# A change to a kernel

A Trainium2 kernel in raw Bass. Each change is traced through the code before it is run; then its result is given, and at the end why.

## The inputs

From the reference program:

~~~python
D_MODEL = 1024
BATCH = 1
SEQ = 256
DEPTH = 2
N_MEM = 256
EPS = 1e-6
Q_BLOCK = 128
FFN_DIM = 2816
A_HEADS = 4
A_Q_LORA = 384
A_KV_LORA = 256
A_NOPE = 128
A_ROPE = 64
A_V = 128
ROPE_BASE = 10000.0
B_HEADS = 4
B_HEAD_DIM = 128
B_WIDTH = B_HEADS * B_HEAD_DIM
B_CONV = 4
B_CHUNK = 128
C_HEADS = 8
C_Q_LORA = 384
C_KV_LORA = 256
C_NOPE = 128
C_V = 128
IDX_HEADS = 8
IDX_DIM = 64
TOPK_MAX = 256
X_HEADS = 4
X_HEAD_DIM = 128
AB_IN = A_Q_LORA + A_KV_LORA + A_ROPE + 3 * B_WIDTH
AB_SPLITS = (A_Q_LORA, A_Q_LORA + A_KV_LORA, A_Q_LORA + A_KV_LORA + A_ROPE,
             A_Q_LORA + A_KV_LORA + A_ROPE + B_WIDTH, A_Q_LORA + A_KV_LORA + A_ROPE + 2 * B_WIDTH)
AB_MIX = A_HEADS * A_V + B_WIDTH
C_IN = C_Q_LORA + C_KV_LORA + IDX_HEADS * IDX_DIM + IDX_DIM + IDX_HEADS
C_SPLITS = (C_Q_LORA, C_Q_LORA + C_KV_LORA, C_Q_LORA + C_KV_LORA + IDX_HEADS * IDX_DIM,
            C_Q_LORA + C_KV_LORA + IDX_HEADS * IDX_DIM + IDX_DIM)
N_EVEN = (DEPTH + 1) // 2
~~~

The reference program's inputs, by name, type and shape:

~~~text
x: float32 [1, 256, 1024]
mem: float32 [1, 256, 1024]
positions: int32 [1, 256]
norm_g: float32 [2, 8, 1024]
mem_norm_g: float32 [2, 1024]
ffn_w_gate: float32 [2, 2, 1024, 2816]
ffn_w_up: float32 [2, 2, 1024, 2816]
ffn_w_down: float32 [2, 2, 2816, 1024]
xa_wq: float32 [2, 1024, 512]
xa_wk: float32 [2, 1024, 512]
xa_wv: float32 [2, 1024, 512]
xa_wo: float32 [2, 512, 1024]
ab_w_in: float32 [1, 1024, 2240]
ab_w_out: float32 [1, 1024, 1024]
mla_cq_g: float32 [1, 384]
mla_ckv_g: float32 [1, 256]
mla_w_uq: float32 [1, 384, 768]
mla_w_ukv: float32 [1, 256, 1024]
ml_conv_w: float32 [1, 4, 512]
ml_conv_b: float32 [1, 512]
ml_wq: float32 [1, 4, 128, 128]
ml_wk: float32 [1, 4, 128, 128]
ml_w_gates: float32 [1, 1536, 8]
ml_b_gates: float32 [1, 8]
ml_gn_g: float32 [1, 512]
ml_skip: float32 [1, 512]
c_w_in: float32 [1, 1024, 1224]
c_w_out: float32 [1, 1024, 1024]
c_cq_g: float32 [1, 384]
c_ckv_g: float32 [1, 256]
c_w_uq: float32 [1, 384, 1024]
c_w_uk: float32 [1, 8, 256, 128]
c_w_uv: float32 [1, 8, 256, 128]
~~~

## The kernel

This version passes the check below. Parts that the changes do not touch are left out, as marked.

~~~python
import numpy as np
import concourse.bass as bass
from concourse import mybir
from contextlib import ExitStack
F32, F32R, I32 = mybir.dt.float32, mybir.dt.float32r, mybir.dt.int32
ALU, ACT, AX = mybir.AluOpType, mybir.ActivationFunctionType, mybir.AxisListType
P = 128
TOK, D, L = 256, 1024, 2
NT, KT = TOK // P, D // P
FF = 2816
PAIRS = FF // (2 * P)
EPS = 1e-6
HD = 128
ROPE, HALF = 64, 32
QL, KVL = 384, 256
# ... lines 16 to 23 left out
RAWS = 2
BANKS = 4
# ... lines 26 to 29 left out
def weight_chunks(A):
# ... lines 31 to 33 left out
    def add(name, *parts, split=True, down=False):
        out.append((name, parts, split, down))
    def fill(s):
        if s in FILL:
            n, l, i = FILL[s][1], int(FILL[s][2]), int(FILL[s][4])
            add(FILL[s], cols(A[f'xa_w{n}'][l], 256 * i, 256 * (i + 1)))
    def ffn(s):
# ... lines 41 to 43 left out
        def up(p):
            add(f"G{s}.{p}", cols(g, 2 * P * p, 2 * P * (p + 1)))
            add(f"U{s}.{p}", cols(u, 2 * P * p, 2 * P * (p + 1)))
        up(0)
        for p in range(PAIRS):
            if p + 1 < PAIRS:
                up(p + 1)
            add(f"D{s}.{p}", d[2 * P * p:2 * P * (p + 1)].rearrange("(k p) n -> p k n", p=P), down=True)
    def rows(name, w):
        for i in range(w.shape[0] // (2 * P)):
            add(f"{name}.{i}", w[2 * P * i:2 * P * (i + 1)].rearrange("(k p) n -> p k n", p=P), down=True)
    def cross(l, s):
        fill(s)
        for name in [f"xq{l}.0", f"xq{l}.1"] + XA_FILL[l]:
            i = int(name[4])
            add(name, cols(A[f'xa_w{name[1]}'][l], 256 * i, 256 * (i + 1)))
# ... lines 60 to 63 left out
    for name, c0, c1 in AB_COLS[:7]:
        add(name, cols(w, c0, c1))
    for i in range(2):
        add(f"uq.{i}", cols(A['mla_w_uq'][0], 384 * i, 384 * (i + 1)), split=False)
    add("ukv", cols(A['mla_w_ukv'][0], 0, 1024), split=False)
    add("mwq", A['ml_wq'][0].rearrange("h p n -> p h n"), split=False)
    add("mwk", A['ml_wk'][0].rearrange("h p n -> p h n"), split=False)
    for name, c0, c1 in AB_COLS[7:]:
        add(name, cols(w, c0, c1))
# ... lines 73 to 77 left out
    for name, *parts in C_COLS:
        add(name, *[cols(A['c_w_in'][0], c0, c1) for c0, c1 in parts])
    for i in range(2):
        add(f"cuq.{i}", cols(A['c_w_uq'][0], 512 * i, 512 * (i + 1)), split=False)
    for n in ("uk", "uv"):
        for i in range(2):
            add(f"c{n}_{i}", A[f'c_w_{n}'][0, 4 * i:4 * (i + 1)].rearrange("h (k p) n -> p (h k) n", p=P), split=False)
# ... lines 85 to 88 left out
AB_COLS = [("ab.0", 0, 256), ("ab.1", 256, 512), ("ab.2", 448, 704), ("xm.0", 704, 960), ("xm.1", 960, 1216),
# ... lines 90 to 92 left out
UNITS = [("mla", t, i) for t in range(NT) for i in range(2)]
# ... lines 94 to 105 left out
def bank_uses():
    out = []
    def fill(s):
        if s in FILL:
# ... lines 110 to 116 stand in the diff
        u = units_of(f"xa{l}")
        fill(s)
        xv = XA_FILL[l]
        out.extend([f"xq{l}.0", f"xq{l}.1", f"score{u[0]}", f"score{u[1]}", xv[0], f"score{u[2]}", f"pT{u[0]}"] +
# ... lines 121 to 125 left out
    names("ab.0 ab.1 ab.2 xm.0 xm.1 vm.0 vm.1 cqT.0 cqT.1 ckvT uqn.0 uqr.0 uqn.1 uqr.1 kT.0 kT.1 v.0 v.1 "
# ... lines 127 to 134 left out
    out.extend(f"rel{t}.{i}" for t in range(NT) for i in range(4))
    out.extend(f"cuq.{i}.{j}" for i in range(2) for j in range(2))
    out.extend(f"cuk.{i}" for i in range(4))
    out.extend(f"cuv.{i}.{t}" for i in range(2) for t in range(NT))
    us = units_of("dsa")
    out.extend(f"score{u}" for u in us[:2])
# ... lines 141 to 153 left out
FFNS = {0: 0, 3: 1, 4: 2, 7: 3}
RAW_INPUT = (0, 2, 3, 4, 5, 6, 7)
CROSSES = (2, 6)
LAST_USE = {"uq.0": "uqr.0", "uq.1": "uqr.1", "ukv": "v.1", "mwq": "mq.1", "mwk": "ktok", "cuq.0": "cuq.0.1",
            "cuq.1": "cuq.1.1", "cuk_0": "cuk.1", "cuk_1": "cuk.3", "cuv_0": "cuv.0.1",
            "cuv_1": "cuv.1.1"}
def build(nc, A, out):
    ctx = ExitStack()
    with ctx:
        def sb(name, shape, dt=F32):
            return ctx.enter_context(nc.sbuf_tensor(name, shape, dt))
        def sem(name):
            return ctx.enter_context(nc.semaphore(name))
        raw = sb("raw", [P, RAWS, CH])
# ... lines 168 to 175 stand in the diff
        QT = sb("QT", [P, 8, TOK])
        KTs = sb("KTs", [P, 8, TOK])
        V = sb("V", [P, 2, NT, 512])
        XK = sb("XK", [P, 4, TOK])
        XV = sb("XV", [P, NT, 512])
        work = sb("work", [P, 3200])
# ... lines 182 to 214 left out
        U = len(UNITS)
        nmax = sb("nmax", [P, U, 2])
        esum = sb("esum", [P, U, 2])
        einv = sb("einv", [P, U, 2])
# ... lines 219 to 223 left out
        y = psum[:, 0:4, :].rearrange("p (t a) n -> p t (a n)", t=NT)
        xn = QT[:, :, :].rearrange("p a b -> p (a b)").rearrange("p (t n) -> p t n", t=NT)
        stage = KTs[:, :, :].rearrange("p a b -> p (a b)").rearrange("p (t n) -> p t n", t=NT)
        Vf = V[:, :, :, :].rearrange("p a b c -> p (a b c)")
# ... lines 228 to 233 stand in the diff
        pT = work[:, 2048:3072].rearrange("p (a h k n) -> p a h k n", a=2, h=2, k=2)
        grow, prow = work[:, 2048:2048 + P], work[0:64, 2304:2304 + P]
        rin = work[:, 0:640].rearrange("p (t h n) -> p t h n", t=NT, h=5)
        rout = work[:, 640:1664].rearrange("p (t h n) -> p t h n", t=NT, h=8)
        rtmp = work[:, 1664:2304].rearrange("p (a t h n) -> p a t h n", a=2, t=NT, h=5)
# ... lines 239 to 242 left out
        rbc = latf[:, TOK:2 * TOK]
# ... lines 244 to 264 left out
        C = {c[0]: n for n, c in enumerate(chunks)}
        n_split, n_down, seen_s, seen_d = [], [], 0, 1
        for _, _, split, down in chunks:
            seen_s, seen_d = seen_s + split, seen_d + down
# ... lines 269 to 272 left out
        assert len(T) == len(tickets)
# ... lines 274 to 277 left out
            squares[n] = total
        raw_full = [sem(f"raw_full{i}") for i in range(RAWS)]
        split_hi = sem("split_hi")
        split_lo = sem("split_lo")
# ... lines 282 to 287 stand in the diff
        square_done = [sem(f"square_done{t}") for t in range(NT)]
        rstd_done = [sem(f"rstd_done{t}") for t in range(NT)]
        xn_done = [sem(f"xn_done{t}") for t in range(NT)]
        y0_full, y1_half = sem("y0_full"), sem("y1_half")
# ... lines 292 to 317 left out
        og_done = sem("og_done")
        out_f, out_hi = sem("out_f"), sem("out_hi")
        ki_done, rel_done, rel_used = sem("ki_done"), sem("rel_done"), sem("rel_used")
        act_chain, dve_chain, pool_chain = sem("act_chain"), sem("dve_chain"), sem("pool_chain")
# ... lines 322 to 336 stand in the diff
        def full(name):
            n = T[name]
            return bank_full[n % BANKS], n // BANKS + 1
        def size(c):
# ... lines 341 to 345 left out
            landings.append(count[c % RAWS])
        def landed(c, i=0):
            return raw_full[c % RAWS], landings[c] + 16 * (3 * TURN // RAWS) * i
        def used(c):
# ... lines 350 to 356 stand in the diff
            c = (s // 4 * 8 + 2 * (s % 4)) * KT + k
            return gcol[:, c:c + 1]
        CW, CB, GN, SK, CQ, CKV, CCQ, CCKV, MG = 0, 16, 20, 24, 28, 31, 33, 36, 38
        NP = MG + L * KT
        def mem_gain(name, k):
            c = MG + int(name[2]) * KT + k
# ... lines 363 to 367 left out
        def later(pair, step, i):
            return pair[0], pair[1] + step * i
        block = ctx.enter_context(nc.Block())
        @block.sync
        def _(sp):
# ... lines 373 to 375 left out
            def load_parameters():
# ... lines 377 to 384 left out
                assert r == NP
            def slot_free(c, i=0):
                if c < RAWS:
                    return
                if chunks[c - RAWS][2]:
                    sp.wait_ge(split_lo, n_split[c - RAWS] + 3 * TURN * i)
                else:
                    sp.wait_ge(*used(c - RAWS))
            def load(c, src=None, i=0):
                slot_free(c, i)
                k, n = size(c)
                dst = raw[:, c % RAWS, 0:k * n].rearrange("p (k n) -> p k n", k=k)
                n0 = 0
                for part in (chunks[c][1] if src is None else [src]):
                    n1 = n0 + part.shape[2]
                    sp.dma_start(dst[:, :, n0:n1], part).then_inc(raw_full[c % RAWS], 16)
                    n0 = n1
            def load_ffn(s):
                l, j = s // 4, (s % 4) // 2
                g, u, d = A['ffn_w_gate'][l, j], A['ffn_w_up'][l, j], A['ffn_w_down'][l, j]
                c0 = C[f"G{s}.0"]
                c1 = c0 + 2 + 3 * PEEL
# ... lines 407 to 411 left out
                with sp.Fori(0, TURNS) as i:
                    for q in range(TURN):
                        c, p = c1 + 3 * q, PEEL + q
                        up = [w[:, bass.ds(i * (TURN * 2 * P) + 2 * P * (p + 1), 2 * P)]
# ... lines 416 to 418 left out
                        load(c + 2, d[bass.ds(i * (TURN * 2 * P) + 2 * P * p, 2 * P), :]
                             .rearrange("(k p) n -> p k n", p=P), i)
                for c in range(c1 + 3 * TURN * TURNS, c0 + 3 * PAIRS):
                    load(c)
            c = 0
            while c < len(chunks):
                if chunks[c][0][0] == "G":
                    load_ffn(int(chunks[c][0][1:].split(".")[0]))
                    c += 3 * PAIRS
# ... lines 428 to 435 left out
        def _(pool):
# ... lines 437 to 441 left out
            def load_gain(s):
                row = A['norm_g'][s // 4, 2 * (s % 4) + 1:2 * (s % 4) + 2, :]
                pool.dma_start(gain_row[:, :], row.to_broadcast([P, D])).then_inc(gain_full, 16)
# ... lines 445 to 448 left out
            def rms(name, t):
# ... lines 450 to 452 left out
                f = 4.0 if post and sub in FFNS else float(HD) if name[:3] == "pre" and sub in CROSSES else 1.0
                eps = (eps_in[:, sub, t:t + 1] if post and sub in FFNS
                       else eps_in[:, 5, t:t + 1] if name in ("ccq", "cckv") else f * EPS)
                f /= NORM_WIDTH.get(name, D)
                if post:
                    pool.wait_ge(square_done[t], squares[name] - 1)
                    link(pool.tensor_scalar(part[:, n, t:t + 1], ss[:, n, t, 0:1], f, eps, ALU.mult, ALU.add))
                    eps = part[:, n, t:t + 1]
                pool.wait_ge(square_done[t], squares[name])
                link(pool.tensor_scalar(ms[:, n, t:t + 1], ss[:, n, t, post:post + 1], f, eps, ALU.mult, ALU.add))
                pool.tensor_tensor(rstd[:, n, t:t + 1], ms[:, n, t:t + 1], minus_half[:, 0:1], ALU.pow)\
                    .then_inc(rstd_done[t], 1)
                if name[:3] == "pre" and (sub in FFNS or sub == 5):
                    link(pool.tensor_scalar(eps_in[:, sub, t:t + 1], ms[:, n, t:t + 1],
                                            (4.0 if sub in FFNS else 1.0) * EPS, 0.0, ALU.mult, ALU.add))
# ... lines 468 to 471 left out
            with nc.allow_non_contiguous_dma(reason="256 positions, 96 gate rows"):
# ... lines 473 to 475 left out
            pool.dma_start(b_gates[:, :], A['ml_b_gates'].to_broadcast([P, 8])).then_inc(gates_load, 16)
# ... lines 477 to 514 left out
        def _(pe):
            order = iter(tickets)
            def take(name, i=0):
                n = T[name]
                if isinstance(i, int):
# ... lines 520 to 526 stand in the diff
            def ready(name):
                pe.wait_ge(*freed[name])
            def weights(c, i=0):
                k, n = size(c)
                if chunks[c][2]:
                    pe.wait_ge(split_lo, n_split[c] + 3 * TURN * i)
                    return [w[:, c % RING, 0:k * n].rearrange("p (k n) -> p k n", k=k) for w in (w_hi, w_lo)]
                pe.wait_ge(*landed(c))
                return raw[:, c % RAWS, 0:k * n].rearrange("p (k n) -> p k n", k=k)
            def input_ready(s, t, half):
                pe.wait_ge(input_done[t], 2 * s + half + 1)
            def feature_terms(o, hi, lo, a_hi, a_lo, j, gate=None):
                for k in range(KT):
                    if gate is not None and k % 4 == 0:
                        for t in range(NT):
                            input_ready(gate, t, k // 4)
                    wh, wl = hi[:, k, P * j:P * (j + 1)], lo[:, k, P * j:P * (j + 1)]
                    nc.tensor.matmul(o, wh, a_hi[:, k, :], start=(k == 0), stop=False)
                    nc.tensor.matmul(o, wh, a_lo[:, k, :], start=False, stop=False)
                    last = nc.tensor.matmul(o, wl, a_hi[:, k, :], start=False, stop=(k == KT - 1))
                return last
            def token_terms(o, hi, lo, a_hi, a_lo, t, gate=None):
                for k in range(KT):
                    if gate is not None and k % 4 == 0:
                        input_ready(gate, t, k // 4)
                    ah, al = a_hi[:, k, P * t:P * (t + 1)], a_lo[:, k, P * t:P * (t + 1)]
                    nc.tensor.matmul(o, ah, hi[:, k, :], start=(k == 0), stop=False)
                    nc.tensor.matmul(o, ah, lo[:, k, :], start=False, stop=False)
                    last = nc.tensor.matmul(o, al, hi[:, k, :], start=False, stop=(k == KT - 1))
                return last
            def feature_major(name, a_hi, a_lo, i=0, gate=None):
                hi, lo = weights(C[name], i)
                out_ = take(name, i)
                for j in range(2):
# ... lines 561 to 566 stand in the diff
                out_ = take(name)
                for t in range(NT):
                    last = token_terms(out_[:, 256 * t:256 * t + n], hi, lo, a_hi, a_lo, t)
                filled(name, last)
            def fill(s, half, out_=None):
# ... lines 572 to 574 left out
                if half == 0:
                    pe.wait_ge(mem_split, 4)
                    out_ = take(name)
                hi, lo = weights(C[name])
                terms = feature_terms if name[1] == "k" else token_terms
                last = terms(out_[:, TOK * half:TOK * (half + 1)], hi, lo, m_hi, m_lo, half)
                if half:
                    filled(name, last)
                return out_
            def begin(s, out_=None):
                if out_ is None:
                    out_ = fill(s, 0)
# ... lines 587 to 589 left out
                fill(s, 1, out_)
            def mixer_begin(s, names):
                out_ = fill(s, 0)
                if s not in RAW_INPUT:
                    input_transposes(s, 0)
                fill(s, 1, out_)
                outs = []
                for t in range(NT):
                    for n, name in enumerate(names):
                        if t == 0:
                            outs.append(take(name))
                        hi, lo = weights(C[name])
                        last = token_terms(outs[n][:, 256 * t:256 * (t + 1)], hi, lo, h_hi, h_lo, t,
                                           s if n == 0 else None)
                        if t:
                            filled(name, last)
                        elif n == 0:
                            input_transposes(s, 1)
            def down_half(c, t, half, a_hi, a_lo, first, final):
                hi, lo = weights(c)
                for k in range(2):
                    ah, al = a_hi[:, k, P * t:P * (t + 1)], a_lo[:, k, P * t:P * (t + 1)]
                    for a, w in ((ah, hi), (ah, lo), (al, hi)):
                        last = nc.tensor.matmul(
                            psum[:, 2 * t + half, :], a, w[:, k, 512 * half:512 * (half + 1)],
                            start=(first and k == 0 and a is ah and w is hi),
                            stop=(final and k == 1 and a is al))
                return last
            def down_tile(c, t, a_hi, a_lo, first, final, i=0):
                hi, lo = weights(c, i)
                for k in range(2):
                    ah, al = a_hi[:, k, P * t:P * (t + 1)], a_lo[:, k, P * t:P * (t + 1)]
                    for a, w in ((ah, hi), (ah, lo), (al, hi)):
                        for half in range(2):
                            last = nc.tensor.matmul(
                                psum[:, 2 * t + half, :], a, w[:, k, 512 * half:512 * (half + 1)],
                                start=(first and k == 0 and a is ah and w is hi),
                                stop=(final and k == 1 and a is al))
                return last
            def down(c, a_hi, a_lo, first, i=0):
                for t in range(NT):
                    last = down_tile(c, t, a_hi, a_lo, first, False, i)
                last.then_inc(down_done, 1)
# ... lines 633 to 639 left out
            def last_downs_1(pair, s, first=False):
                for half in range(2):
                    for n, (c, a_hi, a_lo) in enumerate(pair):
# ... lines 643 to 646 left out
                        if half:
                            last.then_inc(down_done, 1)
                        elif final:
                            last.then_inc(y1_half, 1)
            def transposes(name, tiles):
                out_ = take(name)
                for n, tile in enumerate(tiles):
                    last = nc.tensor.transpose(out_[:, P * n:P * (n + 1)], tile, ident[:, :])
                filled(name, last)
            def input_transposes(s, t):
# ... lines 657 to 663 left out
                for k in range(KT):
                    ins = nc.tensor.transpose(y[:, t, P * k:P * (k + 1)], src[:, t, P * k:P * (k + 1)], ident[:, :])
                    if (s, t, k) == (0, 0, 0):
                        ins.then_inc(down_done, 1)
                    if k % 4 == 3:
                        ins.then_inc(turned[t], 1)
            def ffn(s):
                base = FFNS[s] * PAIRS
# ... lines 672 to 681 stand in the diff
                        pe.wait_ge(par_done, 1)
                    down(C[f"D{s}.{p}"], g_hi[:, p % 2], g_lo[:, p % 2], p == 0, i)
                def row_factors():
                    for t in range(NT):
                        pe.wait_ge(rdiag_done, NT * FFNS[s] + t + 1)
# ... lines 687 to 693 left out
                def memory_transposes():
                    for t in range(NT):
                        pe.wait_ge(xn_done[t], 1)
                    for k in range(KT):
                        for t in range(NT):
                            a = TOK * (k % 2) + P * t
                            last = nc.tensor.transpose(psum[:, k // 2, a:a + P], stage[:, t, P * k:P * (k + 1)],
# ... lines 701 to 708 stand in the diff
                    triple(p)
                with pe.Fori(0, TURNS) as i:
                    for q in range(TURN):
# ... lines 712 to 721 stand in the diff
                last_downs_1(pair, s)
            def down_rows(name, i, first=False):
                down(C[f"{name}.{i}"], h_hi[:, 2 * i:2 * i + 2], h_lo[:, 2 * i:2 * i + 2], first)
            def last_rows(name, n):
                return [(C[f"{name}.{i}"], h_hi[:, 2 * i:2 * i + 2], h_lo[:, 2 * i:2 * i + 2]) for i in (n - 2, n - 1)]
            def scores(u):
                kind, t, pair = UNITS[u]
                name = f"score{u}"
                out_ = take(name)
                keys = XK if kind[:2] == "xa" else KTs
                n = P * key_tiles(u)
                for j in range(2):
                    h = 2 * pair + j
                    o = out_[:, TOK * j:TOK * j + n]
# ... lines 736 to 740 left out
                filled(name, last)
# ... lines 742 to 745 left out
            def values(u):
                kind, t, pair = UNITS[u]
                ready(f"pT{u}")
                out_ = take(f"pv{u}")
                n = key_tiles(u)
                for j in range(2):
                    h = 2 * pair + j
                    for k in range(n):
                        v = (XV[:, k, HD * h:HD * (h + 1)] if kind[:2] == "xa"
                             else V[:, h // 4, k, HD * (h % 4):HD * (h % 4 + 1)])
                        last = nc.tensor.matmul(out_[:, P * j:P * (j + 1)], v, pT[:, u % 2, j, k, :],
                                                start=(k == 0), stop=(k == n - 1))
                filled(f"pv{u}", last)
            def up(name, tiles, rows=P):
                out_ = take(name)
                for cols, terms in tiles:
                    for n, (a, b) in enumerate(terms):
                        last = nc.tensor.matmul(out_[0:rows, cols], a, b, start=(n == 0), stop=(n == len(terms) - 1))
                filled(name, last)
            def cross(l, s, out_=None):
                u0, u1, u2, u3 = units_of(f"xa{l}")
                begin(s, out_)
                feature_major(f"xq{l}.0", h_hi, h_lo, gate=s)
                feature_major(f"xq{l}.1", h_hi, h_lo)
# ... lines 770 to 798 left out
            out_ = take("gains")
            filled("gains", nc.tensor.transpose(out_[:, 0:P], grow[:, :], ident[:, :]))
            ffn(0)
            mixer_begin(1, ["ab.0", "ab.1"])
            token_major("ab.2", h_hi, h_lo)
            feature_major("xm.0", h_hi, h_lo)
            feature_major("xm.1", h_hi, h_lo)
            token_major("vm.0", h_hi, h_lo)
            token_major("vm.1", h_hi, h_lo)
# ... lines 808 to 814 left out
            for i in range(2):
                w = weights(C[f"uq.{i}"])
                hw = HD + ROPE
                up(f"uqn.{i}", [(slice(TOK * j, TOK * (j + 1)),
# ... lines 819 to 821 left out
                up(f"uqr.{i}", [(slice(P * t, P * (t + 1)),
# ... lines 823 to 825 left out
            w = weights(C["ukv"])
            for i in range(2):
                up(f"kT.{i}", [(slice(TOK * j, TOK * (j + 1)),
# ... lines 829 to 861 left out
            out_ = take("gates")
# ... lines 863 to 898 left out
            for i in range(2):
                up(f"qc.{i}", [(slice(256 * j, 256 * j + HD + 1),
                                [(mqT[:, 2 * i + j, P:2 * P], state[:, 2 * i + j, :])]) for j in range(2)])
            def numerators(t):
                ready(f"scT.{t}")
                for i in range(2):
                    up(f"num{t}.{i}", [(slice(256 * j, 256 * j + HD + 1),
# ... lines 906 to 922 left out
            token_major("c.2", h_hi, h_lo)
            feature_major("qi.0", h_hi, h_lo)
            feature_major("qi.1", h_hi, h_lo)
# ... lines 926 to 935 left out
            for t in range(NT):
                for i in range(4):
                    up(f"rel{t}.{i}", [(slice(TOK * j, TOK * (j + 1)),
# ... lines 939 to 942 left out
            for i in range(2):
                w = weights(C[f"cuq.{i}"])
                for m in range(2):
                    up(f"cuq.{i}.{m}", [(slice(TOK * j, TOK * (j + 1)),
# ... lines 947 to 949 left out
            for i in range(4):
                w = weights(C[f"cuk_{i // 2}"]).rearrange("p (h k) n -> p h k n", h=4)
                up(f"cuk.{i}", [(slice(TOK * j, TOK * (j + 1)),
                                       [(w[:, 2 * (i % 2) + j, k, :], latT[:, 3 + k, :]) for k in range(2)])
                                      for j in range(2)])
            for i in range(2):
                w = weights(C[f"cuv_{i}"]).rearrange("p (h k) n -> p h k n", h=4)
                for t in range(NT):
                    up(f"cuv.{i}.{t}", [(slice(0, 512), [(tile(latT[:, 3 + k, :], t), w[:, :, k, :])
# ... lines 959 to 965 left out
            for n, u in enumerate(us):
# ... lines 967 to 970 left out
                if n in DSA_FILL:
# ... lines 972 to 974 left out
                    last = down_tile(c, t, h_hi[:, 2 * i:2 * i + 2], h_lo[:, 2 * i:2 * i + 2], i == 0, False)
                    if t == 1:
                        last.then_inc(down_done, 1)
# ... lines 978 to 981 left out
            out_ = fill(6, 0)
            ready(f"pv{us[-1]}")
            last_downs_1(last_rows("co", 4), 5)
            cross(1, 6, out_)
            ffn(7)
            assert next(order, None) is None
        @block.scalar
        def _(act):
# ... lines 990 to 995 left out
            def hi_half(c, i=0):
                k, n = size(c)
                act.wait_ge(*landed(c, i))
                name = chunks[c][0]
                if not isinstance(i, int) and name[0] == "G":
# ... lines 1001 to 1007 stand in the diff
                        ins = nc.scalar.activation(w_hi[:, c % RING, o], raw[:, c % RAWS, o], ACT.Copy,
                                                   scale=mem_gain(name, j))
                    ins.then_inc(split_hi, 1)
# ... lines 1011 to 1018 left out
            def evacuate(name, dst, src=None, func=ACT.Copy, scale=1.0):
                act.wait_ge(*full(name))
                nc.scalar.activation(dst, bank(name) if src is None else src, func, scale=scale)\
# ... lines 1022 to 1029 left out
            def input_hi(s, t, halves=(0, 1)):
                for k in [4 * half + j for half in halves for j in range(4)]:
                    if k % 4 == 0:
                        act.wait_ge(turned[t], 2 * s + k // 4 + 1)
                    ins = nc.scalar.activation(h_hi[:, k, P * t:P * (t + 1)], y[:, t, P * k:P * (k + 1)], ACT.Copy,
# ... lines 1035 to 1037 left out
            def square_half(s, last, t, half):
# ... lines 1039 to 1042 left out
                else:
                    act.wait_ge(down_done, n_down[last])
# ... lines 1045 to 1086 left out
            def ffn(s):
                c0, base = C[f"G{s}.0"], FFNS[s] * PAIRS
                def silu(p, i=0):
                    act.wait_ge(scaled_done, base + p + 1 + TURN * i)
                    nc.scalar.activation(sg[:, p % 2, :], gs[:, p % 2, :], ACT.Silu).then_inc(silu_done, 1)
                def act_hi(p, i=0):
                    act.wait_ge(gu_done, base + p + 1 + TURN * i)
                    nc.scalar.activation(g_hi[:, p % 2].rearrange("p a n -> p (a n)"), gu[:, p % 2, :], ACT.Copy)\
# ... lines 1095 to 1110 left out
                act.wait_ge(rbc_full, FFNS[s] + 1)
                nc.scalar.activation(rbc, psum[:, 0, 0:TOK], ACT.Copy).then_inc(rbc_done, 1)
# ... lines 1113 to 1150 left out
            def output_hi(u):
                kind, t, pair = UNITS[u]
                act.wait_ge(*full(f"pv{u}"))
# ... lines 1154 to 1209 left out
            for i, (name, c0, c1) in enumerate(AB_COLS[:3]):
                split_to(C[name] + 2)
                lo, hi = 256 * i, min(c1, QL + KVL)
                src = bank(name).rearrange("p (t n) -> p t n", t=NT)
                act.wait_ge(*full(name))
# ... lines 1215 to 1218 left out
            act.wait_ge(*freed["ab.1"])
            for t in range(NT):
                square("cq", t, lat[:, t, 0:QL])
            act.wait_ge(*freed["ab.2"])
# ... lines 1223 to 1232 left out
            for name, k in (("cqT.0", 0), ("cqT.1", 2), ("ckvT", 3)):
                n = 1 if name == "cqT.1" else 2
                act.wait_ge(*full(name))
# ... lines 1236 to 1242 left out
            for i in range(2):
                evacuate(f"uqn.{i}", QT[:, 2 * i:2 * i + 2, :].rearrange("p h n -> p (h n)"))
                act.wait_ge(*full(f"uqr.{i}"))
# ... lines 1246 to 1297 left out
            for i in range(2):
                act.wait_ge(*full(f"qc.{i}"))
# ... lines 1300 to 1329 left out
            for name, k in (("ccqT.0", 0), ("ccqT.1", 2), ("cckvT", 3)):
                n = 1 if name == "ccqT.1" else 2
                act.wait_ge(*full(name))
# ... lines 1333 to 1366 left out
        def mlstm_and_mla(dve, link, split_to, row_max, normalise, output_lo):
# ... lines 1368 to 1379 left out
            dve.wait_ge(*full("gates"))
# ... lines 1381 to 1393 left out
            dve.wait_ge(*full("cum"))
# ... lines 1395 to 1405 left out
            for t in range(NT):
                name = f"arow.{t}"
                dve.wait_ge(*full(name))
# ... lines 1409 to 1411 left out
                nc.vector.tensor_tensor(Dm[:, t], row, tri, ALU.add).then_inc(freed[name][0], 1)
# ... lines 1413 to 1435 left out
            for t in range(NT):
                name = f"S.{t}"
                dve.wait_ge(decay_done, t + 1)
                dve.wait_ge(*full(name))
# ... lines 1440 to 1446 left out
            for t in range(NT):
                for i in range(2):
                    name = f"num{t}.{i}"
                    dve.wait_ge(*full(name))
                    src = bank(name).rearrange("p (h n) -> p h n", h=2)[:, :, 0:HD + 1]
                    dst = nd[:, t, 2 * i:2 * i + 2, :]
                    if t == 0:
                        nc.vector.tensor_copy(dst, src).then_inc(freed[name][0], 1)
# ... lines 1455 to 1475 left out
            nc.vector.tensor_scalar(sm[:, 14, :], sm[:, 22, :], 1.0 / HD, EPS, ALU.mult, ALU.add).then_inc(var_done, 1)
# ... lines 1477 to 1480 left out
            for i in range(2):
                name = f"hnT.{i}"
                dve.wait_ge(*full(name))
# ... lines 1484 to 1492 left out
            for i in range(2):
                output_counts[0] += 1
                dve.wait_ge(o_hi_done, output_counts[0])
                for k in (4 + 2 * i, 5 + 2 * i):
                    nc.vector.tensor_tensor(h_lo[:, k, :], otmp[:, k - 4, :], h_hi[:, k, :].bitcast(F32),
# ... lines 1498 to 1501 left out
        def _(dve):
# ... lines 1503 to 1508 left out
            def lo_half(c, i=0):
                k, n = size(c)
                dve.wait_ge(split_hi, n_split[c] + 3 * TURN * i)
                name = chunks[c][0]
                if name[:2] in ("xk", "xv"):
                    for j in range(KT):
                        o = slice(n * j, n * (j + 1))
# ... lines 1516 to 1527 left out
            def scale_rows(name, t, src, dst):
                n = norm_no[name]
                dve.wait_ge(rstd_done[t], n + 1)
                return nc.vector.tensor_scalar(dst, src, rstd[:, n, t:t + 1], None, ALU.mult)
            def input_lo(s, t, halves=(0, 1)):
                for k in [4 * half + j for half in halves for j in range(4)]:
                    if k % 4 == 0:
                        dve.wait_ge(h_hi_done, 4 * s + 2 * t + k // 4 + 1)
                    o = (slice(None), k, slice(P * t, P * (t + 1)))
                    ins = nc.vector.scalar_tensor_tensor(h_lo[o], y[:, t, P * k:P * (k + 1)], gain(s, k),
                                                         h_hi[o].bitcast(F32), ALU.mult, ALU.subtract)
# ... lines 1539 to 1542 left out
            def gained(s, t, halves=(0, 1)):
                for half in halves:
                    o = slice(512 * half, 512 * (half + 1))
# ... lines 1546 to 1549 left out
            def residual(s, t):
# ... lines 1551 to 1553 left out
                nc.vector.scalar_tensor_tensor(x[:, t, :], stage[:, t, :], rstd[:, n, t:t + 1],
                                               x[:, t, :], ALU.mult, ALU.add).then_inc(x_done[t], 1)
# ... lines 1556 to 1590 left out
            def row_scale(s):
                n = norm_no[f"pre{s}"]
                for t in range(NT):
                    dve.wait_ge(rstd_done[t], n + 1)
                    nc.vector.tensor_scalar(rdiag[:, P * t:P * (t + 1)], ident[:, :], rstd[:, n, t:t + 1], None,
# ... lines 1596 to 1611 stand in the diff
                    nc.vector.tensor_tensor(g_lo[:, p % 2].rearrange("p a n -> p (a n)"), gu[:, p % 2, :],
                                            g_hi[:, p % 2].rearrange("p a n -> p (a n)").bitcast(F32),
                                            ALU.subtract).then_inc(g_lo_done, 1)
                def triple(p, i=0):
# ... lines 1616 to 1620 left out
                    if p:
                        lo_half(c + 1, i)
                    act_lo(p, i)
                    if p:
# ... lines 1625 to 1630 stand in the diff
                split_to(c0 + 4)
                dve.wait_ge(rbc_done, FFNS[s] + 1)
                for p in range(PEEL):
                    triple(p)
                with dve.Fori(0, TURNS) as i:
                    for q in range(TURN):
                        triple(PEEL + q, i)
                p = PAIRS - 1
                triple(p - 1)
                nxt[0] = c0 + 3 * PAIRS - 1
# ... lines 1641 to 1645 left out
            def mem_lo():
                for b in range(4):
                    dve.wait_ge(mem_hi_done, b + 1)
                    o = (slice(None), slice(2 * b, 2 * b + 2), slice(None))
# ... lines 1650 to 1652 left out
            def row_max(u):
                kind, t, pair = UNITS[u]
                name = f"score{u}"
                dve.wait_ge(*full(name))
                b = bank(name).rearrange("p (h n) -> p h n", h=2)
                if kind[:2] == "xa":
                    link(nc.vector.tensor_reduce(einv[:, u, :], b, AX.X, ALU.max))
# ... lines 1660 to 1664 left out
                m = (cmask if kind == "mla" else dmask)[:, t, 0:w].unsqueeze(1).to_broadcast([P, 2, w])
                scale = (HD + ROPE) ** -0.5 if kind == "mla" else HD ** -0.5
                nc.vector.scalar_tensor_tensor(s_sb[:, u % 2, :, 0:w], b[:, :, 0:w], scale, m, ALU.mult, ALU.add)\
                    .then_inc(freed[name][0], 1)
                dve.wait_ge(*freed[name])
                nc.vector.tensor_reduce(nmax[:, u, :], s_sb[:, u % 2, :, 0:w], AX.X, ALU.max, negate=True)\
                    .then_inc(max_done, 1)
            def normalise(u):
# ... lines 1673 to 1680 left out
                nc.vector.tensor_tensor(p_sb[:, u % 2, :, 0:w], p_sb[:, u % 2, :, 0:w],
                                        einv[:, u, :].unsqueeze(2).to_broadcast([P, 2, w]), ALU.mult)\
                    .then_inc(prob_done, 1)
            def output_lo(u):
# ... lines 1685 to 1687 left out
                o = (slice(None), slice(2 * pair, 2 * pair + 2), slice(P * t, P * (t + 1)))
                nc.vector.tensor_tensor(h_lo[o], bank(f"pv{u}")[:, 0:2 * P].rearrange("p (h n) -> p h n", h=2),
                                        h_hi[o].bitcast(F32), ALU.subtract).then_inc(freed[f"pv{u}"][0], 1)
# ... lines 1691 to 1729 left out
            for part in TWO_PI:
                link(nc.vector.scalar_tensor_tensor(a0, a1, -part, a0, ALU.mult, ALU.add))
            link(nc.vector.tensor_scalar(a0, a0, 0.5, None, ALU.mult))
            link(nc.vector.scalar_tensor_tensor(a1, a0, -1.0, a0, ALU.mult, ALU.min))
            nc.vector.tensor_scalar(a1, a1, float(np.pi / 2), None, ALU.add).then_inc(sin_args, 1)
# ... lines 1735 to 1780 left out
            dve.wait_ge(*full("c.2"))
# ... lines 1782 to 1849 left out
~~~

## The check

Each version is built for the chip and then run in the instruction-level simulator with its race detector on. The run must end, and the outputs must be finite and agree with the reference within bounds. A version can fail by a data race, a semaphore race, a deadlock, NaN or inf, wrong values, a read of memory that it has not written, or a refusal by the build. The simulator fills memory that was never written with NaN and refuses most reads of bytes that still belong to an earlier tile.

## Change 1, to the kernel above

~~~diff
--- before.py
+++ after.py
@@ -110,7 +110,7 @@
             out.append(FILL[s])
     def ffn(s):
         fill(s)
-        out.extend(f"{w}{s}.{p}" for p in range(PAIRS) for w in "GU")
+        out.extend(f"{w}{s}.{p}{j}" for p in range(PAIRS) for w in "GU" for j in "ab")
     def names(text):
         out.extend(text.split())
     def cross(l, s):
@@ -168,8 +168,8 @@
         w_hi = sb("w_hi", [P, RING, CH], F32R)
         w_lo = sb("w_lo", [P, RING, CH], F32R)
         x = sb("x_state", [P, NT, D])
-        h_hi = sb("h_hi", [P, KT, TOK], F32R)
-        h_lo = sb("h_lo", [P, KT, TOK], F32R)
+        h_both = sb("h_both", [P, KT, 2, TOK], F32R)
+        h_hi, h_lo = h_both[:, :, 0, :], h_both[:, :, 1, :]
         m_hi = sb("m_hi", [P, KT, TOK], F32R)
         m_lo = sb("m_lo", [P, KT, TOK], F32R)
         gain_row = sb("gain_row", [P, D])
@@ -228,6 +228,7 @@
         junk = Vf.rearrange("p (t n) -> p t n", t=NT)
         sg = Vf[:, 0:1024].rearrange("p (a n) -> p a n", a=2)
         gs = work[:, 0:1024].rearrange("p (a n) -> p a n", a=2)
+        up_sum = work[:, 1024:2048].rearrange("p (a n) -> p a n", a=2)
         gu = Vf[:, 1024:2048].rearrange("p (a n) -> p a n", a=2)
         s_sb = work[:, 0:1024].rearrange("p (a h n) -> p a h n", a=2, h=2)
         p_sb = work[:, 1024:2048].rearrange("p (a h n) -> p a h n", a=2, h=2)
@@ -282,6 +283,7 @@
         down_done = sem("down_done")
         bank_full = [sem(f"bank_full{i}") for i in range(BANKS)]
         bank_read = [sem(f"bank_read{i}") for i in range(BANKS)]
+        sum_done = sem("sum_done")
         scaled_done, silu_done, gu_done = sem("scaled_done"), sem("silu_done"), sem("gu_done")
         rdiag_done, rbc_full, rbc_done = sem("rdiag_done"), sem("rbc_full"), sem("rbc_done")
         g_hi_done, g_lo_done = sem("g_hi_done"), sem("g_lo_done")
@@ -322,15 +324,15 @@
         out_done = sem("out_done")
         PEEL, TURN = 1, 4
         TURNS = (PAIRS - PEEL - 2) // TURN
-        assert PEEL + TURN * TURNS + 2 == PAIRS and 2 * TURN % BANKS == 0
+        assert PEEL + TURN * TURNS + 2 == PAIRS and 4 * TURN % BANKS == 0
         assert 3 * TURN % RING == 0 and 3 * TURN % RAWS == 0
+        SUMS = ("Ga", "Gb", "Ua", "Ub")
         freed, count = {}, [0] * BANKS
         for n, name in enumerate(tickets):
             b = n % BANKS
             if name[0] in "GU":
-                s, p = map(int, name[1:].split("."))
-                v = FFNS[s] * PAIRS + p + 1
-                freed[name] = (scaled_done if name[0] == "G" else gu_done, v)
+                s, p = map(int, name[1:-1].split("."))
+                freed[name] = (sum_done, 4 * (FFNS[s] * PAIRS + p) + SUMS.index(name[0] + name[-1]) + 1)
             else:
                 count[b] += 1
                 freed[name] = (bank_read[b], count[b])
@@ -350,7 +352,7 @@
             name, _, _, down = chunks[c]
             if down:
                 return down_done, n_down[c]
-            return full(LAST_USE.get(name, name))
+            return full(name + "b" if name[0] in "GU" else LAST_USE.get(name, name))
         def bank(name):
             return psum[:, 4 + T[name] % BANKS, :]
         def gain(s, k):
@@ -520,7 +522,7 @@
                     assert next(order) == name, name
                 if n >= BANKS:
                     s, v = freed[tickets[n - BANKS]]
-                    pe.wait_ge(s, v + TURN * i)
+                    pe.wait_ge(s, v + 4 * TURN * i)
                 return psum[:, 4 + n % BANKS, :]
             def filled(name, ins):
                 ins.then_inc(bank_full[T[name] % BANKS], 1)
@@ -561,6 +563,22 @@
                     last = feature_terms(out_[:, TOK * j:TOK * (j + 1)], hi, lo, a_hi, a_lo, j,
                                          gate if j == 0 else None)
                 filled(name, last)
+            def gate_or_up(name, i=0, gate=None):
+                hi, lo = weights(C[name], i)
+                for j in range(2):
+                    out_ = take(f"{name}{'ab'[j]}", i)
+                    o = slice(P * j, P * (j + 1))
+                    for k in range(KT):
+                        if gate is not None and j == 0 and k % 4 == 0:
+                            for t in range(NT):
+                                input_ready(gate, t, k // 4)
+                        if k:
+                            nc.tensor.matmul(out_[:, 0:TOK], lo[:, k, o], h_hi[:, k, :], start=False, stop=False)
+                        last = nc.tensor.matmul(out_[:, :], hi[:, k, o], h_both[:, k].rearrange("p a n -> p (a n)"),
+                                                start=(k == 0), stop=(k == KT - 1))
+                        if k == 0:
+                            nc.tensor.matmul(out_[:, 0:TOK], lo[:, k, o], h_hi[:, k, :], start=False, stop=False)
+                    filled(f"{name}{'ab'[j]}", last)
             def token_major(name, a_hi, a_lo):
                 hi, lo = weights(C[name])
                 n = size(C[name])[1]
@@ -672,10 +690,10 @@
                 def act_ready(p, i=0):
                     pe.wait_ge(g_lo_done, base + p + 1 + TURN * i)
                 def triple(p, i=0):
-                    feature_major(f"G{s}.{p + 1}", h_hi, h_lo, i=i)
+                    gate_or_up(f"G{s}.{p + 1}", i)
                     if p == 0:
                         row_factors()
-                    feature_major(f"U{s}.{p + 1}", h_hi, h_lo, i=i)
+                    gate_or_up(f"U{s}.{p + 1}", i)
                     act_ready(p, i)
                     if (s, p) == (0, 0):
                         pe.wait_ge(mem_split, 4)
@@ -701,8 +719,8 @@
                                                        ident[:, :])
                     last.then_inc(mem_full, 1)
                 begin(s)
-                feature_major(f"G{s}.0", h_hi, h_lo, gate=s)
-                feature_major(f"U{s}.0", h_hi, h_lo)
+                gate_or_up(f"G{s}.0", gate=s)
+                gate_or_up(f"U{s}.0")
                 if s == 0:
                     memory_transposes()
                 for p in range(PEEL):
@@ -712,10 +730,11 @@
                         triple(PEEL + q, i)
                 for p in range(PEEL + 1, PEEL + TURN * TURNS + 1):
                     for w in "GU":
-                        assert next(order) == f"{w}{s}.{p}"
+                        for j in "ab":
+                            assert next(order) == f"{w}{s}.{p}{j}"
                 p = PAIRS - 1
-                feature_major(f"G{s}.{p}", h_hi, h_lo)
-                feature_major(f"U{s}.{p}", h_hi, h_lo)
+                gate_or_up(f"G{s}.{p}")
+                gate_or_up(f"U{s}.{p}")
                 pair = [(C[f"D{s}.{q}"], g_hi[:, q % 2], g_lo[:, q % 2]) for q in (p - 1, p)]
                 act_ready(p - 1)
                 last_downs_0(pair, ready=lambda: act_ready(p))
@@ -1001,7 +1020,7 @@
                     act.wait_ge(down_done, n_down[c + 2] - 2 + TURN * i)
                 elif c >= RING:
                     s, v = used(c - RING)
-                    act.wait_ge(s, v + (0 if s is down_done else 2 * TURN // BANKS) * i)
+                    act.wait_ge(s, v + (0 if s is down_done else 4 * TURN // BANKS) * i)
                 if name[:2] in ("xk", "xv"):
                     for j in range(KT):
                         o = slice(n * j, n * (j + 1))
@@ -1596,16 +1615,24 @@
                                             ALU.mult).then_inc(rdiag_done, 1)
             def ffn(s):
                 c0, base = C[f"G{s}.0"], FFNS[s] * PAIRS
+                def sums(w, p, dst, i=0):
+                    for j in range(2):
+                        name = f"{w}{s}.{p}{'ab'[j]}"
+                        dve.wait_ge(*later(full(name), 4 * TURN // BANKS, i))
+                        nc.vector.tensor_reduce(dst[:, p % 2, TOK * j:TOK * (j + 1)],
+                                                bank(name).rearrange("p (a n) -> p n a", a=2), AX.X, ALU.add)\
+                            .then_inc(sum_done, 1)
+                    dve.wait_ge(sum_done, freed[name][1] + 4 * TURN * i)
                 def gate_scale(p, i=0):
-                    dve.wait_ge(*later(full(f"G{s}.{p}"), 2 * TURN // BANKS, i))
-                    nc.vector.tensor_tensor(gs[:, p % 2, :].rearrange("p (a n) -> p a n", a=2),
-                                            bank(f"G{s}.{p}").rearrange("p (a n) -> p a n", a=2),
-                                            rbc.unsqueeze(1).to_broadcast([P, 2, TOK]), ALU.mult)\
+                    if p:
+                        sums("G", p, gs, i)
+                    g = gs[:, p % 2, :].rearrange("p (a n) -> p a n", a=2)
+                    nc.vector.tensor_tensor(g, g, rbc.unsqueeze(1).to_broadcast([P, 2, TOK]), ALU.mult)\
                         .then_inc(scaled_done, 1)
                 def gate_up(p, i=0):
+                    sums("U", p, up_sum, i)
                     dve.wait_ge(silu_done, base + p + 1 + TURN * i)
-                    dve.wait_ge(*later(full(f"U{s}.{p}"), 2 * TURN // BANKS, i))
-                    nc.vector.tensor_tensor(gu[:, p % 2, :], sg[:, p % 2, :], bank(f"U{s}.{p}"), ALU.mult)\
+                    nc.vector.tensor_tensor(gu[:, p % 2, :], sg[:, p % 2, :], up_sum[:, p % 2, :], ALU.mult)\
                         .then_inc(gu_done, 1)
                 def act_lo(p, i=0):
                     dve.wait_ge(g_hi_done, base + p + 1 + TURN * i)
@@ -1625,6 +1652,7 @@
                         lo_half(c + 2, i)
                 split_to(c0 + 2)
                 row_scale(s)
+                sums("G", 0, gs)
                 split_to(c0 + 3)
                 if s == 0:
                     mem_lo()
~~~

### Trace

1. Inventory, in diff order.
- `bank_uses`: each G/U pair now takes four tickets, Ga, Gb, Ua, Ub.
- `h_both` [P, KT, 2, TOK] replaces two tensors; `h_hi` and `h_lo` become views of it.
- `up_sum` is work[:, 1024:2048]; `sum_done` is a new semaphore.
- The assertion uses `4 * TURN % BANKS`; `freed` for G/U becomes `sum_done`; `used` goes to the "b" ticket.
- `take` steps by `4 * TURN * i`; `gate_or_up` is new and is called in `triple`, the prologue and the tail.
- The ACT slot wait steps by `4 * TURN // BANKS`.
- DVE gains `sums`; `gate_scale` works in place; `gate_up` reads `up_sum`; `sums("G", 0, gs)` comes after `row_scale`.

2. Arithmetic of one output block. Per k the wide matmul puts hi·h_hi in columns 0:256 and hi·h_lo in 256:512. The narrow one adds lo·h_hi to 0:256. Adding the two halves gives the old three terms. The moving operand `h_both[:, k]` is 2×256 contiguous elements, so it flattens to 512, and the output is 512 fp32, exactly one 2 KiB bank.

3. Does the narrow matmul ever run ahead of the clear? At k=0 the wide one with `start=(k == 0)` is issued first and the narrow one follows with start=False. At k=1..7 the narrow one precedes the wide one. PE matmuls start and complete in program order. The last instruction at k=7 is the wide matmul with stop, and `filled` is attached to it. One group is open per bank, so no second start clears its bits.

4. Input gating. For j=0, k=0 and k=4 wait `input_ready(gate, t, k // 4)` for both t before either matmul. j=1 comes later on the same queue. This covers both halves of `h_both`.

5. Ticket order on PE. PAIRS=11, PEEL=1, TURN=4, so TURNS=2. Prologue: G0a, G0b, U0a, U0b. `triple(0)`: pair 1. The loop body names pairs 2..5 and runs twice, covering 2..9. The manual `next(order)` loop runs p=2..9 in order G a, G b, U a, U b, matching `bank_uses`. The tail takes pair 10.

6. Bank reuse. A turn has 16 tickets, 4 per bank, so bank indices repeat. G2a in turn 0 waits for G1a: 4(base+1)+1 = 4·base+5. In turn 1 it stands for G6a and waits +16 = 4·base+21, which is 4(base+5)+1, G5a. Pair 10 waits on pair 9 with absolute values, e.g. 4·base+37 for Ga. The first non-FFN tickets afterwards wait for pair 10's sums, up to 4·base+44; the next FFN starts at base+11 pairs, i.e. +44. The counts agree.

7. Full counts. `later(full(name), 4 * TURN // BANKS, i)` adds 4 per turn, equal to four fills per bank. The ring: `n_down[c + 2] - 2` for G(p+1) names D(p-2), four chunks earlier, so the ring distance is 4. U(p+1) then reuses G(p) and waits for `G..b`; D(p) reuses U(p) and waits for `U..b`, each +4 per turn. Gb full implies Ga's matmuls finished, by PE order.

8. Do the sums come in the order of `SUMS`? Lines 1616 to 1620 are left out. The `if p:` in `gate_scale` and the placement of `sums("G", 0, gs)` fit gate before up for each p, and the printed `triple(p - 1)` shows one pair per triple. In that order DVE increments Ga, Gb, Ua, Ub, and its queue is strict FIFO. The exact call lines cannot be quoted.

9. Possible deadlock at p=0. PE's G1a needs G0a freed. U1 comes after `row_factors`, and the row factors feed `rbc_done`. If G0 had been summed only in `gate_scale(0)`, after `dve.wait_ge(rbc_done, ...)`, PE would wait at G1a and never reach `row_factors`. The early `sums("G", 0, gs)` breaks that cycle: it needs only G0a and G0b full. PE then does G1a and G1b, the row factors, and waits for U0's sum at U1a. ACT gives rbc, DVE passes `rbc_done`, and `gate_up(0)` sums U0 before it waits for `silu_done`. For D0, ACT waits for G0b full, already true. For s=0, `mem_lo` needs the memory transposes, which PE issues before G1. No cycle remains.

10. Middle trip, p=1. PE's G2a needs G1a's sum, which `gate_scale(1)` makes after G1b full. U2a needs the sum of U1a, made after U1b full. PE filled both before D0, and D0 needs `g_lo_done` of p=0. Last trip: pair 10 needs pair 9's sums, made in `triple(9)`, whose inputs PE filled a trip earlier.

11. Same-engine hazards on DVE. The reductions write gs or up_sum; `dve.wait_ge(sum_done, freed[name][1] + 4 * TURN * i)` waits for the b value, so both halves have completed before the multiply reads them. This matters because, as the VectorE page of the Trainium skill states, the drain does not make a same-engine read-after-write safe. For p=0 the wait stands inside the early call. The in-place multiply then increments `scaled_done`, which ACT's silu awaits.

12. Overwrites of slots. gs[p%2] was last read by silu(p-2), and `gate_up(p-2)` waited for `silu_done`. up_sum[p%2] was last read by multiply p-2, whose `gu_done` feeds g_hi and which `act_lo(p-2)` waited for through `g_hi_done`. TURN is even, so parity holds across trips.

13. Does up_sum collide with another user of work 1024:2048? It overlaps `p_sb`, `rout` and part of `rtmp`. Before an FFN, PE's transposes of p_sb precede G0 on PE, and DVE writes only after G0b or U0a is full. Afterwards, the mixers' writes depend on the FFN result through gu, g_hi, g_lo and down. The early gs write at 0:1024 likewise waits for G0b full. `grow` begins at 2048 and `prow` at 2304. Lines 239 to 242 are left out and may hold other aliases; nothing printed collides.

14. Operands. `tensor_reduce` has one PSUM input [P, 256, 2] with steps 1 and 256, the partition in dim 0, and an fp32 SBUF output [P, 256]. `AX.X` folds the innermost dimension of two. All engines involved may read this memory, and fp32 output raises no precision question. PE writes the bank again only after its `sum_done` value, so there is no bank collision.

15. The views. Every printed use indexes three dimensions: `h_hi[o]`, `h_hi[:, k, :].bitcast(F32)`, `h_hi[:, 2 * i:2 * i + 2]`. These are legal on strided views with row step 512. A flattening of (k n) would not be, and none is printed. SBUF size is unchanged: two 8×256 become one 8×2×256.

16. Weighing. No printed fault survives. The riskiest new access is the p=0 gate reduction with its bank release, closed by `sums("G", 0, gs)` ahead of the `rbc_done` wait and by the trailing `sum_done` wait. Residual risk lies in unseen aliases and flattenings. The version is expected to pass.

Verdict before the run: it passes the check (chance of passing: 85 in 100).

### Result

The version passed the check. It also gave the right result on a Trainium2 chip.

## Why change 1 passed

A near version deadlocked:

~~~text
DeadlockException: Deadlock detected!
simulate(): machine quiescent with 43 timeline(s) still parked — deadlock:
  core 0 I-1085: parked on SemWait { wait: SyncWait { sync_type: semaphore, id: 113, ant_name: Some("sum_done"), wait_mode: sem_ge_imm, wait_value: Some(1), wait_reg: None }, receive_overhead_ns: 29 }
  core 0 I-1103: parked on DeviceA
~~~

From that version to this one:

~~~diff
--- before.py
+++ after.py
@@ -1625,5 +1625,6 @@
                     dve.wait_ge(sum_done, freed[name][1] + 4 * TURN * i)
                 def gate_scale(p, i=0):
-                    sums("G", p, gs, i)
+                    if p:
+                        sums("G", p, gs, i)
                     g = gs[:, p % 2, :].rearrange("p (a n) -> p a n", a=2)
                     nc.vector.tensor_tensor(g, g, rbc.unsqueeze(1).to_broadcast([P, 2, TOK]), ALU.mult)\
@@ -1652,4 +1653,5 @@
                 split_to(c0 + 2)
                 row_scale(s)
+                sums("G", 0, gs)
                 split_to(c0 + 3)
                 if s == 0:
~~~

The weakest place is the first gate of each FFN. With the a/b tickets, G0 and U0 now fill all four banks. PE's `take` for the first half of G1 therefore waits on `freed` of G0's first half: `sum_done` at 4·0 + 0 + 1 = 1 in FFN 0. `triple(0)` issues `gate_or_up(f"G{s}.{p + 1}", i)` before `row_factors()`. DVE calls `gate_scale(0)` only after `dve.wait_ge(rbc_done, FFNS[s] + 1)`, and ACT signals `rbc_done` after `rbc_full`, which depends on the row factors.

The near version summed G0 inside `gate_scale`. PE waited for a sum, DVE for `rbc_done`, ACT for PE. Its message shows I-1085 parked on `sum_done` at 1; the message names no engine, but in the printed code only PE's take for the first half of G1 waits on `sum_done` for that value, since DVE's own waits on it use the b values, 2 and up. `sums("G", 0, gs)` after `row_scale(s)`, with `if p:` preventing a second sum, needs only G0's two full banks and frees both before the `rbc_done` wait. U0 needs no early sum, because U1 is taken after `row_factors()`.

In the kernel before the change, G0 and U0 took two banks, so G1 and U1 used the other two. The deciding rule, that a wait must not need an increment issued behind a dependent wait, comes from the code. The given result says the chip run was right.

The trace in hindsight. Step 9 decided it, and named the very cycle the near version ran into.

Step 7 says the G wait "names D(p-2), four chunks earlier". For the loop's first trip, p=1, this is false: there is no D(-1), and four chunks before G2 stands U0. The change does not alter the G wait.

Steps 10 and 13 also overstate some waits. `sums` waits for one half's bank and reduces it before it waits for the other half. So the sum of G1a needs only G1a full, the sum of U1a only U1a full, and the early write to `gs` only G0a full, not the b half. The conclusions stand, since the a half is filled first on the same PE queue and already follows the earlier PE work.

Its ring of 4 is also inferred, since the definition is left out. Step 8 rests on left-out call lines for the order of the sums, and steps 13 and 15 on unseen aliases and flattenings. The pass settles these for the simulator's schedule. The recounts in step 6 (5, 21, 37, 44) hold.

To carry over. When a change doubles the bank tickets per tile, recheck the first tiles of the pipeline: find which release the next `take` now waits for, and whether that release is issued behind a wait on work that the same PE queue issues later.
